# A change to a kernel

A Trainium2 kernel in raw Bass for eight cores. Each change is traced through the code before it is run; then its result is given, and at the end why.

## The inputs

From the reference program:

~~~python
D_MODEL = 1024
BATCH = 8
SEQ = 2048
DEPTH = 1
DEC_BATCH = 128
DEC_SEQ = 8
EPS = 1e-5
W_MIX = D_MODEL
W_CONV = W_MIX // 2
W_SSM = W_MIX - W_CONV
CONV_W = 3
SSM_H = 16
N_GROUPS = W_SSM // SSM_H
STATE_P = 64
D_FF = ((8 * D_MODEL // 3 + 255) // 256) * 256
def setup_inputs(seed: int = 0) -> dict:
    key = jax.random.key(seed)
    ks = jax.random.split(key, 26)
    nrm = jax.random.normal
    lam_im_base = math.pi * jnp.arange(STATE_P, dtype=jnp.float32)
    return {
        'x_prompt': nrm(ks[0], (BATCH, SEQ, D_MODEL), jnp.float32),
        'x_sample': nrm(ks[1], (DEC_BATCH, DEC_SEQ, D_MODEL), jnp.float32),
        'cache_conv': nrm(ks[2], (DEPTH, DEC_BATCH, CONV_W - 1, W_CONV), jnp.float32),
        'state_ssm_re': 0.5 * nrm(ks[3], (DEPTH, DEC_BATCH, N_GROUPS, STATE_P), jnp.float32),
        'state_ssm_im': 0.5 * nrm(ks[4], (DEPTH, DEC_BATCH, N_GROUPS, STATE_P), jnp.float32),
        'norm_mix': 1.0 + 0.02 * nrm(ks[5], (DEPTH, D_MODEL), jnp.float32),
        'w_in': nrm(ks[6], (DEPTH, D_MODEL, 3 * W_CONV + W_SSM), jnp.float32) * D_MODEL ** -0.5,
        'conv_w': nrm(ks[7], (DEPTH, CONV_W, W_CONV), jnp.float32) * CONV_W ** -0.5,
        'ssm_lam_re': -0.5 + 0.01 * nrm(ks[8], (DEPTH, N_GROUPS, STATE_P), jnp.float32),
        'ssm_lam_im': lam_im_base + 0.01 * nrm(ks[9], (DEPTH, N_GROUPS, STATE_P), jnp.float32),
        'ssm_log_dt': jax.random.uniform(ks[10], (DEPTH, N_GROUPS), jnp.float32,
                                         minval=math.log(1e-3), maxval=math.log(1e-1)),
        'ssm_b_re': nrm(ks[11], (DEPTH, N_GROUPS, STATE_P, SSM_H), jnp.float32) * (2 * SSM_H) ** -0.5,
        'ssm_b_im': nrm(ks[12], (DEPTH, N_GROUPS, STATE_P, SSM_H), jnp.float32) * (2 * SSM_H) ** -0.5,
        'ssm_c_re': nrm(ks[13], (DEPTH, N_GROUPS, SSM_H, STATE_P), jnp.float32) * STATE_P ** -0.5,
        'ssm_c_im': nrm(ks[14], (DEPTH, N_GROUPS, SSM_H, STATE_P), jnp.float32) * STATE_P ** -0.5,
        'ssm_d': nrm(ks[15], (DEPTH, W_SSM), jnp.float32),
        'w_glu': nrm(ks[16], (DEPTH, W_SSM, W_SSM), jnp.float32) * W_SSM ** -0.5,
        'b_glu': 0.01 * nrm(ks[17], (DEPTH, W_SSM), jnp.float32),
        'w_out': nrm(ks[18], (DEPTH, W_MIX, D_MODEL), jnp.float32) * W_MIX ** -0.5,
        'norm_ffn': 1.0 + 0.02 * nrm(ks[19], (DEPTH, D_MODEL), jnp.float32),
        'w_gate': nrm(ks[20], (DEPTH, D_MODEL, D_FF), jnp.float32) * D_MODEL ** -0.5,
        'w_up': nrm(ks[21], (DEPTH, D_MODEL, D_FF), jnp.float32) * D_MODEL ** -0.5,
        'w_down': nrm(ks[22], (DEPTH, D_FF, D_MODEL), jnp.float32) * D_FF ** -0.5,
        'norm_final': 1.0 + 0.02 * nrm(ks[23], (D_MODEL,), jnp.float32),
    }
~~~

## The kernel

This version passes the check below. Parts that the changes do not touch are left out, as marked.

~~~python
import math
from contextlib import ExitStack
from itertools import cycle
import numpy as np
import concourse.bass as bass
import concourse.mybir as mybir
from concourse.bass_utils import run_bass_kernel_spmd
F32 = mybir.dt.float32
BF16 = mybir.dt.bfloat16
AF = mybir.ActivationFunctionType
ALU = mybir.AluOpType
MUL, ADD, SUB = ALU.mult, ALU.add, ALU.subtract
NCORES = 8
D = 1024
DFF = 2816
NF = 22
EPS = 1e-5
NPOS = 2176
NTILE = 17
NC_ = 272
NCP = 256
INV2PI = 1.0 / (2.0 * math.pi)
TWO_PI = 6.2831845
MAGIC = 12582912.0
O_LR, O_LI, O_LD = 0, 16, 32
O_I9, O_DREP = 48, 64
NPT = 128
O_BR, O_BI, O_CR, O_CI = 128, 384, 640, 896
NPB = 1152
A_BG, A_CW, A_M, A_EPS, A_HPI, A_IOTA = 0, 4, 16, 18, 19, 20
NPA = 276
CH5 = [(lo, min(lo + 436, NPOS)) for lo in range(0, NPOS, 436)]
W_ORDER = [12, 13, 14, 15, 8, 4, 9, 5, 0, 10, 6, 1, 11, 7, 2, 3]
NWI = 6
SLOT = {m: n % NWI for n, m in enumerate(W_ORDER)}
class Sig:
    def __init__(self, sem, at, known):
        self.sem = sem
        self.at = at
        self.known = known
        self.n = 0
    def up(self, key, by=1):
        self.n += by
        self.at[key] = self.n
        return by
    def __call__(self, key):
        return self.sem, self.at[key] if self.known else 1
class Banks:
    def __init__(self):
        self.holder = [None] * 8
        self.of = {}
    def turn(self, b, key, sig, by):
        was = self.holder[b]
        self.holder[b] = (sig, by)
        self.of[key] = b
        return [] if was is None else [was[0](was[1])]
def build_nc():
    counts = {}
    program(counts, False)
    return program(counts, True)
def program(counts, known):
    nc = bass.Bass("TRN2", target_bir_lowering=False)
    dt_in = lambda n, s: nc.dram_tensor(n, s, F32, kind="ExternalInput").ap()
    dt_out = lambda n, s: nc.dram_tensor(n, s, F32, kind="ExternalOutput").ap()
# ... lines 65 to 69 left out
    g1_d = dt_in("g1", [D])
    g2_d = dt_in("g2", [D])
    g3_d = dt_in("g3", [D])
    win_d = dt_in("win", [16, 128, 1024])
# ... lines 74 to 81 left out
    x1_s = nc.dram_tensor("x1_s", [NPOS, D], F32, kind="Internal").ap()
    with ExitStack() as st, nc.allow_non_contiguous_dma(reason="small param layouts"):
        base = (nc.sbuf_base + 63) // 64 * 64
        room = nc.sbuf_usable_end - base - 64
        st.enter_context(nc.sbuf_tensor("slab", [128, room // 4], F32))
        T = lambda name, off, shape, dt=F32: nc.alloc_sbuf_tensor_at(name, list(shape), dt, offset=base + off)
        PSUM = st.enter_context(nc.psum_tensor("PSUM", [128, 8, 512], F32))
        def sig(name):
            return Sig(st.enter_context(nc.semaphore("s_" + name)), counts.setdefault(name, {}), known)
        XT = T("XT", 0, [128, 8, NPOS], BF16)
        MIX = [T("MIX%d" % k, 34816 + k * 4352, [128, NPOS], BF16) for k in range(8)]
        UB = [T("UB%d" % j, 69632 + j * 4352, [128, NPOS], BF16) for j in range(4)]
        BLT = T("BLT", 87040, [128, 4, 8, 2, 128], BF16)
        WOUT = [T("WOUT%d" % k, o, [128, D], BF16) for k, o in enumerate(
            (133888, 135936, 137984, 140032, 162560 + 4 * 2048, 162560 + 5 * 2048, 162560 + 2 * 2048, 112128))]
        VX = [T("VX%d" % i, 103424 + i * 10880, [128, 10, NC_]) for i in range(2)]
        XR = [T("XR%d" % i, o, [128, D]) for i, o in enumerate((
# ... lines 99 to 101 left out
        XN = [T("XN%d" % i, o, [128, D], BF16) for i, o in enumerate((119808, 121856, 158944, 192384))]
        ZR = [T("Z%d" % i, 125184 + i * 4352, [128, 2, 4, NC_], BF16) for i in range(2)]
        IDF = T("IDF", 123904, [128, 2, 128])
        G1B = T("G1B", 125184, [128, D])
        BDR = T("BDR", 67584, [128, 16, 32])
        NBDI = T("NBDI", 61472 + 2048, [128, 16, 32])
        COS = [T("COS%d" % i, 133888 + i * 8192, [128, 4, NCP]) for i in range(2)]
        SIN = [T("SIN%d" % i, 133888 + i * 8192 + 4096, [128, 4, NCP]) for i in range(2)]
# ... lines 110 to 112 left out
        PARP = T("PARP", 152320, [128, NPB - NPT])
        WIN = [T("WIN%d" % i, 162560 + i * 2048, [128, 8, 128], BF16) for i in range(NWI)]
        WGLU = T("WGLU", 162560, [128, 4, 512], BF16)
        KT = T("KT", 174848, [128, 4, 8, 128], BF16)
        CH = T("CH", 183040, [128, 16, 8, 2, 32], BF16)
        CA = [T("CA0", 60928, [128, 8, NC_])] * 3 + [T("CA3", 103424, [128, 8, NC_])]
        ZN = T("ZN", 150272 + 8192, [128, 2, 16, 16])
        GT = [T("GT%d" % i, 125184 + i * 1024, [128, 436], BF16) for i in range(4)]
        G2B = T("G2B", 69632, [128, D])
        JNK0 = T("JNK0", 67584, [128, D], BF16)
        PB = [T("PB%d" % i, o, [128, 8, 16, 16]) for i, o in enumerate((133888, 142080, 87040, 95232))]
        TB = [T("TB%d" % i, o, [128, 4112], BF16) for i, o in enumerate((53248, 183040))]
        CLR = T("CLR", 34816, [128, 16, 9, 16])
        CLI = T("CLI", 34816 + 9216, [128, 16, 9, 16])
        CLP = T("CLP", 143104, [128, 16, 9, 16])
        q_off = [61472]
        m_off = [199424]
        def qt(name, n=256):
            t = T(name, q_off[0], [128, n])
            q_off[0] += n * 4
            return t
        def mt(name, shape, dt=F32):
            n = 2 if dt == BF16 else 4
            for s in shape[1:]:
                n *= s
            t = T(name, m_off[0], shape, dt)
            m_off[0] = (m_off[0] + n + 31) // 32 * 32
            return t
        bbr, bbi, qb, qd = (qt(n) for n in ("bbr", "bbi", "qb", "qd"))
        PART = mt("PART", [128, NPT])
        PARA = mt("PARA", [128, NPA])
        H0 = mt("H0", [128, 2, 16, 16])
        XC = [mt("XC%d" % i, [128, 436]) for i in range(2)]
        CCH = mt("CCH", [128, 4, 2, 16])
        OSC = mt("OSC", [128, 4, 2, 17])
        IDB = mt("IDB", [128, 128], BF16)
        IDH = [T("IDH%d" % i, 65568 + 256 * i, [128, 128], BF16) for i in range(2)]
        SS = [mt("SS%d" % i, [128, NTILE]) for i in range(3)]
        RS = [mt("RS%d" % i, [128, NTILE]) for i in range(3)]
        L9R = mt("L9R", [128, 16, 9])
        L9I = mt("L9I", [128, 16, 9])
        RR = mt("RR", [128, 16])
        F8 = mt("F8", [128, 16])
        ZPO = mt("ZPO", [128, 2, 16])
# ... lines 157 to 159 left out
        ACT_ = [T("ACT%d" % f, 34816 + f * 4352, [128, NPOS], BF16) for f in range(NF)]
        WD = [T("WD%d" % f, 130560 + f * 2048, [128, D], BF16) for f in range(NF)]
        WGU = [T("WGU%d" % i, 175616 + i * 4096, [128, 2, 8, 128], BF16) for i in range(3)]
        SIL = [T("SIL%d" % i, 187904 + i * 1792, [128, 436]) for i in range(2)]
        G3B = T("G3B", 191488, [128, D])
        X1R = [T("X1R%d" % i, i * 4096, [128, D]) for i in range(4)]
        YO = [T("YO%d" % i, 16384 + i * 4096, [128, D]) for i in range(3)]
        JNK = T("JNK", 28672, [128, D], BF16)
        LDX = [sig("ldx%d" % i) for i in range(10)]
        LDX2 = [sig("ldx2_%d" % i) for i in range(8)]
        LDPT, LDPA, LDG1, LDPP, LDPC, LDH0, LDCC, LDG2, LDG3 = (
            sig(n) for n in ("ldpt", "ldpa", "ldg1", "ldpp", "ldpc", "ldh0", "ldcc", "ldg2", "ldg3"))
        LDW = [sig("ldw%d" % i) for i in range(NWI)]
        LDGLU, LDWO, LDWD = sig("ldglu"), sig("ldwo"), sig("ldwd")
        LDGU = [sig("ldgu%d" % i) for i in range(3)]
        STX = [sig("stx%d" % i) for i in range(8)]
        LDX1 = [sig("ldx1_%d" % i) for i in range(4)]
        STY = [sig("sty%d" % i) for i in range(3)]
        STO = sig("sto")
        TR, PJ, BTP, KTM, EP, ES, YP, GL, WO, GU, DN = (
            sig(n) for n in ("tr", "pj", "btp", "ktm", "ep", "es", "yp", "gl", "wo", "gu", "dn"))
        PA, SQ, RT, XTA, UBA, MKA, KTA, TBA, XCA, HAL, CAA, GEL, ZHA, SGA, SLA = (
            sig(n) for n in ("pa", "sq", "rt", "xta", "uba", "mka", "kta", "tba", "xca", "hal", "caa", "gel",
                             "zha", "sga", "sla"))
        PV, RCP, XNV, XTV, VXV, LV, TPV, MXV, ZNV, GTV, X1V, ACV, Y1V, YOV, KTV, TBV = (
            sig(n) for n in ("pv", "rcp", "xnv", "xtv", "vxv", "lv", "tpv", "mxv", "znv", "gtv", "x1v",
                             "acv", "y1v", "yov", "ktv", "tbv"))
        PP, CHP = (sig(n) for n in ("pp", "chp"))
        BK = Banks()
        pt_ = lambda o, n: PART[:, o:o + n]
        pp_ = lambda o, n: PARP[:, o - NPT:o - NPT + n]
        HPI = PARA[:, A_HPI:A_HPI + 1]
        IOTA = PARA[:, A_IOTA:A_IOTA + NCP]
        M_ = [PARA[:, A_M:A_M + 1], PARA[:, A_M + 1:A_M + 2]]
# ... lines 194 to 199 left out
        tbo = lambda r: TB[r][:, 16:].rearrange("p (m c) -> p m c", c=32)[:, :, 0:16]
        pbo = lambda n: PB[n][:, :, :, :].rearrange("p q a h -> p (q a) h")
        b8 = lambda t: w16(t).unsqueeze(1).to_broadcast([128, 8, 16, 16])
        b16 = lambda t: t[:, :].unsqueeze(2).to_broadcast([128, 16, 16])
        h16 = lambda o: pp_(o, 256).rearrange("p (a h) -> p a h", h=16)
        w16 = lambda t: t[:, :].rearrange("p (a h) -> p a h", h=16)
        c4 = lambda o: h16(o).unsqueeze(2).to_broadcast([128, 16, 9, 16])
        l4 = lambda t: t[:, :, :].unsqueeze(3).to_broadcast([128, 16, 9, 16])
        kv = lambda b: PSUM[:, b, :].rearrange("p (j s h) -> p j s h", j=4, s=8)
        idf, idg = IDF[:, 0, :], IDF[:, 1, :]
        caf = [t[:, :, :].rearrange("p s c -> p (s c)") for t in CA]
        flat = lambda v: v[:, :, :].rearrange("p s c -> p (s c)")
        xt_sig = lambda ci, t, hh: XTV if hh == 1 and (ci == 1 or t % 2) else XTA
        ub_sig = lambda j: UBA
        last_q = lambda t: min(q for q in range(5) if CH5[q][1] >= (t + 1) * 128)
        need_t = lambda q: (CH5[q][1] + 127) // 128
        def tensor(e):
            eight = cycle(range(8))
            four = cycle(range(4))
            def tr(ci, t):
                i = t % 4
                e.wait_ge(*XNV((ci, t)))
                if ci == 0 and t == 0:
                    e.wait_ge(*PP("idb"))
                for hh in range(2):
                    b = next(eight)
                    for w in BK.turn(b, ("tr", ci, t, hh), xt_sig(ci, t, hh), (ci, t, hh)):
                        e.wait_ge(*w)
                    for kk in range(4):
                        k = hh * 4 + kk
                        mm = e.matmul(PSUM[:, b, kk * 128:(kk + 1) * 128], lhsT=XN[i][:, k * 128:(k + 1) * 128],
                                      rhs=IDB[:, :], start=True, stop=True)
                    mm.then_inc(TR.sem, TR.up((ci, t, hh)))
            def xt_ready(ci, q):
                t = need_t(q) - 1
                e.wait_ge(*XTA((ci, t, 0)))
                e.wait_ge(*xt_sig(ci, t, 1)((ci, t, 1)))
                if t > 0:
                    e.wait_ge(*xt_sig(ci, t - 1, 1)((ci, t - 1, 1)))
            def proj(ring, m, q, by, key):
                lo, hi = CH5[q]
                i = SLOT[m]
                b = next(ring)
                if q == 0:
                    e.wait_ge(*LDW[i](m))
                for w in BK.turn(b, ("pj", m, q), by, key):
                    e.wait_ge(*w)
                for k in range(8):
                    mm = e.matmul(PSUM[:, b, 0:hi - lo], lhsT=WIN[i][:, k, :], rhs=XT[:, k, lo:hi],
                                  start=(k == 0), stop=(k == 7))
                mm.then_inc(PJ.sem, PJ.up((m, q)))
            def cx(j, q):
                proj(four, 8 + j, q, XCA, (j, q))
                proj(four, 4 + j, q, VXV, (j, q))
            def bm(j):
                e.wait_ge(*TPV((j, 0)))
                for q in range(5):
                    proj(four, j, q, MXV, (j, q))
            def e_prompt(j):
                e.wait_ge(*MKA((j, 3)))
                e.wait_ge(*ub_sig(j)((j, 4)))
                for k in range(4):
                    for w in BK.turn(4 + k, ("e", j, k), LV, ("s2", j, k // 2)):
                        e.wait_ge(*w)
                for ri in range(2):
                    for s in range(8):
                        for k in range(4):
                            mm = e.matmul(PSUM[:, 4 + k, ri * NCP:(ri + 1) * NCP],
                                          lhsT=BLT[32 * k:32 * k + 32, j, 7 - s, ri, :],
                                          rhs=UB[j][32 * k:32 * k + 32, s * NC_:s * NC_ + NCP],
                                          start=(s == 0), stop=(s == 7), tile_position=(32 * k, 0),
                                          skip_group_check=True)
                mm.then_inc(EP.sem, EP.up(j))
            def e_sample():
                for k in range(4):
                    for w in BK.turn(4 + k, ("es", k), ZNV, "last"):
                        e.wait_ge(*w)
                for j in range(4):
                    for ri in range(2):
                        col = (ri * 4 + j) * 16
                        for s in range(8):
                            for k in range(4):
                                mm = e.matmul(PSUM[:, 4 + k, col:col + 16],
                                              lhsT=BLT[32 * k:32 * k + 32, j, 7 - s, ri, :],
                                              rhs=UB[j][32 * k:32 * k + 32, s * NC_ + NCP:(s + 1) * NC_],
                                              start=(s == 0), stop=(s == 7), tile_position=(32 * k, 0),
                                              skip_group_check=True)
                mm.then_inc(ES.sem, ES.up("es"))
            def b_table(j, ring):
                e.wait_ge(*PV("tb1"))
# ... lines 290 to 301 left out
            def k_table():
                b = next(four)
                for w in BK.turn(b, "kt", KTA, "last"):
                    e.wait_ge(*w)
# ... lines 306 to 314 left out
                mm.then_inc(KTM.sem, KTM.up("kt"))
            def y_out(j, ring):
                z = ZR[j % 2]
                e.wait_ge(*LV(("p1", j, 1)))
                e.wait_ge(*ZHA(("h", j)))
                if j == 0:
                    e.wait_ge(*KTA("last"))
                    e.wait_ge(*CHP("last"))
                for s in range(8):
                    b = next(ring)
                    for w in BK.turn(b, ("y", j, s), GEL, (j, s)):
                        e.wait_ge(*w)
                    for tau in range(s + 1):
                        e.matmul(PSUM[:, b, 0:NC_], lhsT=KT[:, j, tau, :],
                                 rhs=UB[j][:, (s - tau) * NC_:(s - tau + 1) * NC_], start=(tau == 0), stop=False,
                                 skip_group_check=True)
                    for ri in range(2):
                        for k in range(4):
                            mm = e.matmul(PSUM[32 * k:32 * k + 32, b, 0:NC_], lhsT=CH[:, 4 * j + k, s, ri, :],
                                          rhs=z[:, ri, k, :], start=False, stop=(ri == 1),
                                          tile_position=(0, 32 * k), skip_group_check=True)
                    mm.then_inc(YP.sem, YP.up((j, s)))
            def glu(q):
                lo, hi = CH5[q]
                e.wait_ge(*GEL((3, (hi - 1) // NC_)))
                for m in range(4):
                    b = next(eight)
                    for w in BK.turn(b, ("gl", q, m), SGA, (q, m)):
                        e.wait_ge(*w)
                    for k in range(4):
                        mm = e.matmul(PSUM[:, b, 0:hi - lo], lhsT=WGLU[:, k, m * 128:(m + 1) * 128],
                                      rhs=MIX[4 + k][:, lo:hi], start=(k == 0), stop=(k == 3))
                    mm.then_inc(GL.sem, GL.up((q, m)))
            def w_out(t):
                e.wait_ge(*GTV((last_q(t), 3)))
                for half in range(2):
                    b = next(eight)
                    for w in BK.turn(b, ("wo", t, half), X1V, (t, half)):
                        e.wait_ge(*w)
                    for k in range(8):
                        mm = e.matmul(PSUM[:, b, :], lhsT=MIX[k][:, t * 128:(t + 1) * 128],
                                      rhs=WOUT[k][:, half * 512:(half + 1) * 512], start=(k == 0), stop=(k == 7))
                    mm.then_inc(WO.sem, WO.up((t, half)))
# ... lines 358 to 387 left out
                xt_ready(0, q)
                for j in range(4):
                    proj(eight, 12 + j, q, ub_sig(j), (j, q))
            b_table(0, eight)
            e_prompt(0)
            k_table()
            for q in range(5):
                cx(0, q)
                if q < 3:
                    b_table(q + 1, four)
            for i in range(4):
                if i:
                    bm(i - 1)
                    y_out(i - 1, four)
                if i < 3:
                    for q in range(4):
                        cx(i + 1, q)
                    e_prompt(i + 1)
                    cx(i + 1, 4)
            e_sample()
            y_out(3, four)
            bm(3)
            e.wait_ge(*LDGLU(3))
            for q in range(5):
                glu(q)
            e.wait_ge(*LDWO(6))
            for t in range(NTILE):
                w_out(t)
                if t >= 3:
                    tr(1, t - 3)
            tr(1, 14)
            gate_up(0, 0)
            tr(1, 15)
            gate_up(0, 1)
            tr(1, 16)
            for q in range(2, 5):
                gate_up(0, q)
            for f in range(1, NF):
                for q in range(5):
                    gate_up(f, q)
            for t in range(NTILE):
                down(t)
        def scalar(e):
            def sq(ci, t, x, junk):
                e.activation(out=junk, in_=x, func=AF.Square, accum_out=SS[ci][:, t:t + 1]).then_inc(
                    SQ.sem, SQ.up((ci, t)))
            def rt(ci, t, n):
                e.wait_ge(*SQ((ci, t + n - 1)))
                e.activation(out=RS[ci][:, t:t + n], in_=SS[ci][:, t:t + n], func=AF.Sqrt, scale=1.0 / D,
                             bias=PARA[:, A_EPS:A_EPS + 1]).then_inc(RT.sem, RT.up((ci, t)))
            def sq0(t):
                e.wait_ge(*LDX[t % 10](("x", t)))
                if t:
                    e.wait_ge(*SQ((0, t - 1)))
                sq(0, t, XR[t % 10][:, :], JNK0[:, :])
            def xt(ci, t, hh):
                b = BK.of["tr", ci, t, hh]
                e.wait_ge(*TR((ci, t, hh)))
                e.copy(out=XT[:, hh * 4:hh * 4 + 4, t * 128:(t + 1) * 128],
                       in_=PSUM[:, b, :].rearrange("p (k c) -> p k c", k=4)).then_inc(XTA.sem, XTA.up((ci, t, hh)))
            def xts(ci, t):
                for hh in range(2):
                    if xt_sig(ci, t, hh) is XTA:
                        xt(ci, t, hh)
            def ub(j, q):
                lo, hi = CH5[q]
                b = BK.of["pj", 12 + j, q]
                e.wait_ge(*PJ((12 + j, q)))
                e.copy(out=UB[j][:, lo:hi], in_=PSUM[:, b, 0:hi - lo]).then_inc(UBA.sem, UBA.up((j, q)))
            def ubs(q):
                for j in range(4):
                    ub(j, q)
            def mask(j, g):
                b = BK.of["bt", j, g]
                e.wait_ge(*BTP((j, g)))
                if (j, g) == (0, 0):
                    e.wait_ge(*PV("tb1"))
                e.copy(out=BLT[:, j, 2 * g:2 * g + 2, :, :].rearrange("p q r s -> p (q r s)"),
                       in_=PSUM[:, b, :]).then_inc(MKA.sem, MKA.up((j, g)))
            def masks(j):
                for g in range(4):
                    mask(j, g)
            def angles(j):
                if j < 2:
                    e.wait_ge(*PV("cli" if j else "tb0"))
                if j >= 2:
                    e.wait_ge(*LV(("sm", j - 2, 1)))
                for k in range(4):
                    pr = 4 * j + k
                    e.activation(out=SIN[j % 2][:, k, :], in_=IOTA, func=AF.Copy, scale=F8[:, pr:pr + 1]).then_inc(
                        TBA.sem, TBA.up(("a", j, k)))
            def sines(j):
                c, s = t3(COS[j % 2]), t3(SIN[j % 2])
                e.wait_ge(*TBV(("t", j)))
                e.activation(out=c, in_=s, func=AF.Abs).then_inc(TBA.sem, TBA.up(("abs", j)))
                e.wait_ge(*TBA(("abs", j)))
                e.activation(out=c, in_=c, func=AF.Sin, scale=-TWO_PI, bias=HPI).then_inc(TBA.sem, TBA.up(("cos", j)))
                e.activation(out=s, in_=s, func=AF.Sin, scale=TWO_PI).then_inc(TBA.sem, TBA.up(("sin", j)))
            def xc(j, q):
                lo, hi = CH5[q]
                b = BK.of["pj", 8 + j, q]
                e.wait_ge(*PJ((8 + j, q)))
                if (j, q) > (0, 1):
                    e.wait_ge(*VXV((j, q - 2) if q >= 2 else (j - 1, q + 3)))
                e.copy(out=XC[(5 * j + q) % 2][:, 0:hi - lo], in_=PSUM[:, b, 0:hi - lo]).then_inc(
                    XCA.sem, XCA.up((j, q)))
            def halo(j):
                v = VX[j % 2]
                e.wait_ge(*VXV((j, 4)))
                e.copy(out=v[:, 0:2, 1:NCP], in_=v[:, 8:10, 0:NCP - 1]).then_inc(HAL.sem, HAL.up(("h", j)))
                e.mul(out=v[:, 0:2, 0:1], in_=PARA[:, 0:2].unsqueeze(2), mul=0.0).then_inc(HAL.sem, HAL.up(("z", j)))
                e.copy(out=v[:, 0:2, NCP:NC_], in_=CCH[:, j, :, :]).then_inc(HAL.sem, HAL.up(("c", j)))
                e.copy(out=OSC[:, j, :, :], in_=v[:, 8:10, NCP - 1:NC_]).then_inc(HAL.sem, HAL.up(("o", j)))
            def tap(j):
                if j == 0:
                    e.wait_ge(*BTP((3, 3)))
                    e.wait_ge(*KTM("kt"))
                elif j < 3:
                    e.wait_ge(*MXV((j - 1, 4)))
                else:
                    e.wait_ge(*TPV((2, 0)))
                    e.wait_ge(*HAL(("o", 2)))
                e.activation(out=caf[j], in_=flat(VX[j % 2])[:, 2 * NC_:], func=AF.Copy,
                             scale=PARA[:, A_CW + 3 * j + 2:A_CW + 3 * j + 3]).then_inc(CAA.sem, CAA.up(j))
            def z_const(i):
                e.mul(out=ZR[i][:, :, :, 0:1], in_=PARA[:, 0:8].rearrange("p (a b c) -> p a b c", a=2, b=4),
                      mul=0.0).then_inc(ZHA.sem, ZHA.up(("c", i)))
            def z_h0(j):
                if j >= 2:
                    e.wait_ge(*YP((j - 2, 7)))
                e.copy(out=ZR[j % 2][:, :, :, NCP:NC_], in_=H0[:, :, 4 * j:4 * j + 4, :]).then_inc(
                    ZHA.sem, ZHA.up(("h", j)))
            def gelu(j):
                if j == 2:
                    e.wait_ge(*MXV((2, 4)))
                for s in range(8):
                    b = BK.of["y", j, s]
                    e.wait_ge(*YP((j, s)))
                    e.activation(out=MIX[4 + j][:, s * NC_:(s + 1) * NC_], in_=PSUM[:, b, 0:NC_],
                                 func=AF.Gelu_apprx_tanh).then_inc(GEL.sem, GEL.up((j, s)))
# ... lines 528 to 627 left out
                    xc(i + 1, 0)
                    xc(i + 1, 1)
                    if i:
                        z_h0(i + 1)
                    sines(i + 1)
                    xc(i + 1, 2)
                    xc(i + 1, 3)
            gelu(3)
            for q in range(5):
                lo, hi = CH5[q]
                for m in range(4):
                    b = BK.of["gl", q, m]
                    e.wait_ge(*GL((q, m)))
                    if q:
                        e.wait_ge(*GTV((q - 1, m)))
                    e.activation(out=GT[m][:, 0:hi - lo], in_=PSUM[:, b, 0:hi - lo], func=AF.Sigmoid,
                                 bias=PARA[:, A_BG + m:A_BG + m + 1]).then_inc(SGA.sem, SGA.up((q, m)))
            for t in range(NTILE):
                e.wait_ge(*X1V((t, 1)))
                if t >= 4:
                    e.wait_ge(*TR((1, t - 4, 1)))
                sq(1, t, X2[t % 8][:, :], XN[t % 4][:, :])
                rt(1, t, 1)
                if t >= 3:
                    xts(1, t - 3)
            def silu(f, q):
                lo, hi = CH5[q]
                n = 5 * f + q
                b = BK.of["gu", f, q, 0]
                e.wait_ge(*GU((f, q, 0)))
                if n >= 2:
                    e.wait_ge(*ACV(((n - 2) // 5, (n - 2) % 5)))
                e.activation(out=SIL[n % 2][:, 0:hi - lo], in_=PSUM[:, b, 0:hi - lo], func=AF.Silu).then_inc(
                    SLA.sem, SLA.up((f, q)))
            xts(1, 14)
            for q in range(5):
                silu(0, q)
                if q < 2:
                    xts(1, 15 + q)
# ... lines 667 to 673 left out
        def vector(e):
            def tt(o, a, b, op, key, *after):
                for k in after:
                    e.wait_ge(*PV(k))
                e.tensor_tensor(out=o, in0=a, in1=b, op=op).then_inc(PV.sem, PV.up(key))
            def rnd(o, a, key, *after):
                for k in after:
                    e.wait_ge(*PV(k))
                e.tensor_scalar(out=o, in0=a, scalar1=MAGIC, scalar2=MAGIC, op0=ADD, op1=SUB).then_inc(
                    PV.sem, PV.up(key))
            def less1(o, a, key, *after):
                for k in after:
                    e.wait_ge(*PV(k))
                e.tensor_scalar(out=o, in0=a, scalar1=-1.0, scalar2=None, op0=ADD).then_inc(PV.sem, PV.up(key))
            def quot0(p, lr, li, s0, s1):
                tt(s0, lr, lr, MUL, p + "s0")
                tt(s1, li, li, MUL, p + "s1")
                tt(s0, s0, s1, ADD, p + "s", p + "s1")
                e.wait_ge(*PV(p + "s"))
                e.reciprocal(out=s0, in_=s0).then_inc(PV.sem, PV.up(p + "r"))
            def quot1(p, nr, Li, lr, li, o_r, o_i, s0, s1, *after):
                tt(o_r, nr, lr, MUL, p + "a", p + "r", *after)
                tt(s1, Li, li, MUL, p + "b")
                tt(o_i, Li, lr, MUL, p + "e")
                tt(o_r, o_r, s1, ADD, p + "c", p + "b")
                tt(s1, nr, li, MUL, p + "f", p + "c")
                tt(o_r, o_r, s0, MUL, p + "qr", p + "c")
                tt(o_i, o_i, s1, SUB, p + "g", p + "f")
                tt(o_i, o_i, s0, MUL, p + "qi", p + "g")
            def rcp(ci, t, n):
                e.wait_ge(*RT((ci, t)))
                e.reciprocal(out=RS[ci][:, t:t + n], in_=RS[ci][:, t:t + n]).then_inc(RCP.sem, RCP.up((ci, t)))
            def xn0(t, n=2):
                rcp(0, t, n)
                e.wait_ge(*RCP((0, t)))
                for u in range(t, t + n):
                    if u == 0:
                        e.wait_ge(*LDG1(0))
                    if u >= 4:
                        e.wait_ge(*TR((0, u - 4, 1)))
                    e.scalar_tensor_tensor(out=XN[u % 4][:, :], in0=XR[u % 10][:, :], scalar=RS[0][:, u:u + 1],
                                           in1=G1B[:, :], op0=MUL, op1=MUL).then_inc(XNV.sem, XNV.up((0, u)))
            def xn1(t):
                rcp(1, t, 1)
                e.wait_ge(*RCP((1, t)))
                e.scalar_tensor_tensor(out=XN[t % 4][:, :], in0=X2[t % 8][:, :], scalar=RS[1][:, t:t + 1],
                                       in1=G2B[:, :], op0=MUL, op1=MUL).then_inc(XNV.sem, XNV.up((1, t)))
            def xt(ci, t):
                if xt_sig(ci, t, 1) is XTA:
                    return
                b = BK.of["tr", ci, t, 1]
                e.wait_ge(*TR((ci, t, 1)))
                e.tensor_copy(out=XT[:, 4:8, t * 128:(t + 1) * 128],
                              in_=PSUM[:, b, :].rearrange("p (k c) -> p k c", k=4)).then_inc(
                    XTV.sem, XTV.up((ci, t, 1)))
            def turn(j):
                e.wait_ge(*TBA(("a", j, 3)))
                e.tensor_scalar(out=t3(COS[j % 2]), in0=t3(SIN[j % 2]), scalar1=MAGIC, scalar2=MAGIC, op0=ADD,
                                op1=SUB).then_inc(TBV.sem, TBV.up(("r", j)))
            def unturn(j):
                e.wait_ge(*TBV(("r", j)))
                e.tensor_tensor(out=t3(SIN[j % 2]), in0=t3(SIN[j % 2]), in1=t3(COS[j % 2]), op=SUB).then_inc(
                    TBV.sem, TBV.up(("t", j)))
            def vx(j, q):
                lo, hi = CH5[q]
                b = BK.of["pj", 4 + j, q]
                e.wait_ge(*PJ((4 + j, q)))
                e.wait_ge(*XCA((j, q)))
                if j == 1 and q == 0:
                    e.wait_ge(*TR((0, 16, 1)))
                if j >= 2 and q == 0:
                    e.wait_ge(*HAL(("o", j - 2)))
                e.tensor_tensor(out=flat(VX[j % 2])[:, 2 * NC_ + lo:2 * NC_ + hi], in0=PSUM[:, b, 0:hi - lo],
                                in1=XC[(5 * j + q) % 2][:, 0:hi - lo], op=MUL).then_inc(VXV.sem, VXV.up((j, q)))
            def mix(j, q):
                lo, hi = CH5[q]
                b = BK.of["pj", j, q]
                if (j, q) == (0, 0):
                    e.wait_ge(*CHP("last"))
                e.wait_ge(*PJ((j, q)))
                e.tensor_tensor(out=MIX[j][:, lo:hi], in0=PSUM[:, b, 0:hi - lo], in1=caf[j][:, lo:hi],
                                op=MUL).then_inc(MXV.sem, MXV.up((j, q)))
            def taps(j, k):
                vf = flat(VX[j % 2])
                if k == 1:
                    e.wait_ge(*HAL(("c", j)))
                    e.wait_ge(*CAA(j))
                else:
                    e.wait_ge(*TPV((j, 1)))
                e.scalar_tensor_tensor(out=caf[j], in0=vf[:, k * NC_:k * NC_ + 8 * NC_],
                                       scalar=PARA[:, A_CW + 3 * j + k:A_CW + 3 * j + k + 1], in1=caf[j], op0=MUL,
                                       op1=ADD).then_inc(TPV.sem, TPV.up((j, k)))
            def scan_part(j, hk, part):
                c, s, z = COS[j % 2], SIN[j % 2], ZR[j % 2]
                ks = slice(2 * hk, 2 * hk + 2)
                cb = c[:, ks, :].unsqueeze(1).to_broadcast([128, 2, 2, NCP])
                sn = s[:, ks, :].unsqueeze(1).to_broadcast([128, 2, 2, NCP])
                ev = PSUM[:, 4 + 2 * hk:6 + 2 * hk, :].rearrange("p k (r c) -> p r k c", r=2)
                if part == 0:
# ... lines 773 to 787 left out
                if part == 2:
                    e.wait_ge(*LV(("b", j, hk)))
                    for ri in range(2):
                        for kk in range(2):
                            pr = 4 * j + 2 * hk + kk
                            e.tensor_tensor_scan(out=S1[:, ri, kk, :], data0=RR[:, pr:pr + 1].to_broadcast([128, NCP]),
                                                 data1=S3[:, ri, kk, :], initial=0.0, op0=MUL, op1=ADD).then_inc(
                                LV.sem, LV.up(("sc" if ri + kk == 2 else (ri, kk), j, hk)))
                if part == 3:
                    e.wait_ge(*LV(("sc", j, hk)))
                    e.tensor_tensor(out=f4(S2), in0=f4(S1), in1=cb, op=MUL).then_inc(LV.sem, LV.up(("cm", j, hk)))
                    e.tensor_tensor(out=f4(S3), in0=f4(S1), in1=sn, op=MUL).then_inc(LV.sem, LV.up(("sm", j, hk)))
                if part == 4:
# ... lines 801 to 806 left out
                    two = (((S2, 0), (S3, 1), SUB), ((S3, 0), (S2, 1), ADD))
                    for ri, (a, b, op) in enumerate(two):
                        e.tensor_tensor(out=z[:, ri, ks, 1:NCP], in0=a[0][:, a[1], :, 0:NCP - 1],
                                        in1=b[0][:, b[1], :, 0:NCP - 1], op=op).then_inc(
                            LV.sem, LV.up(("z%d" % ri, j, hk)))
                        e.tensor_tensor(out=ZPO[:, ri, 4 * j + 2 * hk:4 * j + 2 * hk + 2],
                                        in0=a[0][:, a[1], :, NCP - 1], in1=b[0][:, b[1], :, NCP - 1],
                                        op=op).then_inc(LV.sem, LV.up(("p%d" % ri, j, hk)))
            def first_half(i):
                scan_part(i, 0, 0)
                vx(i, 4)
                mix(i - 1, 0)
                mix(i - 1, 1)
                scan_part(i, 0, 1)
                mix(i - 1, 2)
                scan_part(i, 0, 2)
                mix(i - 1, 3)
                mix(i - 1, 4)
                scan_part(i, 0, 3)
                if i < 3:
# ... lines 827 to 830 left out
            def act(f, q):
                lo, hi = CH5[q]
                b = BK.of["gu", f, q, 1]
                if f == 12 and q == 0:
                    for u in range(10, 16):
                        e.wait_ge(*STX[u % 8](u))
                e.wait_ge(*GU((f, q, 1)))
                e.wait_ge(*SLA((f, q)))
                e.tensor_tensor(out=ACT_[f][:, lo:hi], in0=PSUM[:, b, 0:hi - lo],
                                in1=SIL[(5 * f + q) % 2][:, 0:hi - lo], op=MUL).then_inc(ACV.sem, ACV.up((f, q)))
# ... lines 841 to 917 left out
            vx(0, 4)
            for i in range(4):
                if i:
                    first_half(i)
                scan_part(i, 1, 0)
                scan_part(i, 1, 1)
                if i < 3:
                    vx(i + 1, 0)
                scan_part(i, 1, 2)
                if i < 3:
                    vx(i + 1, 1)
                scan_part(i, 1, 3)
                if i < 3:
                    taps(i, 1)
                    vx(i + 1, 2)
                scan_part(i, 1, 4)
                if i < 3:
                    taps(i, 0)
                    vx(i + 1, 3)
            es = PSUM[:, 4:8, 0:128].rearrange("p k (r j b) -> p r j k b", r=2, j=4)
            z4 = lambda ri: ZN[:, ri, :, :].rearrange("p (j k) b -> p j k b", j=4)
            l8 = lambda t: t[:, :, 8].unsqueeze(2).to_broadcast([128, 16, 16])
            s_a = S1[:, 0, 0, :].rearrange("p (a b) -> p a b", a=16)
            s_b = S1[:, 0, 1, :].rearrange("p (a b) -> p a b", a=16)
            e.wait_ge(*LV(("p1", 3, 1)))
            e.wait_ge(*ES("es"))
            for ri, (c0, c1, op) in enumerate(((L9R, L9I, SUB), (L9I, L9R, ADD))):
                if ri:
                    e.wait_ge(*ZNV(("s", 0)))
                e.tensor_tensor(out=s_a, in0=H0[:, 0, :, :], in1=l8(c0), op=MUL).then_inc(ZNV.sem, ZNV.up(("a", ri)))
                e.tensor_tensor(out=s_b, in0=H0[:, 1, :, :], in1=l8(c1), op=MUL).then_inc(ZNV.sem, ZNV.up(("b", ri)))
                e.wait_ge(*ZNV(("b", ri)))
                e.tensor_tensor(out=ZN[:, ri, :, :], in0=s_a, in1=s_b, op=op).then_inc(ZNV.sem, ZNV.up(("s", ri)))
                e.wait_ge(*ZNV(("s", ri)))
                for j in range(4):
                    e.tensor_tensor(out=z4(ri)[:, j], in0=z4(ri)[:, j], in1=es[:, ri, j], op=ADD).then_inc(
                        ZNV.sem, ZNV.up("last" if (ri, j) == (1, 3) else (ri, j)))
            taps(3, 1)
            taps(3, 0)
            for q in range(5):
                mix(3, q)
            for q in range(5):
                lo, hi = CH5[q]
                e.wait_ge(*GL((q, 3)))
                for m in range(4):
                    e.wait_ge(*SGA((q, m)))
                    e.tensor_tensor(out=MIX[4 + m][:, lo:hi], in0=MIX[4 + m][:, lo:hi], in1=GT[m][:, 0:hi - lo],
                                    op=MUL).then_inc(GTV.sem, GTV.up((q, m)))
            e.wait_ge(*LDG2(0))
            for t in range(NTILE):
                x = X2[t % 8]
                e.wait_ge(*LDX2[t % 8](t))
                for half in range(2):
                    b = BK.of["wo", t, half]
                    xs = x[:, half * 512:(half + 1) * 512]
                    e.wait_ge(*WO((t, half)))
                    e.tensor_tensor(out=xs, in0=PSUM[:, b, :], in1=xs, op=ADD).then_inc(X1V.sem, X1V.up((t, half)))
                if t:
                    xn1(t - 1)
                if t >= 3:
# ... lines 978 to 1002 left out
        def gpsimd(e):
            def load_win(n):
                i, m = n % NWI, W_ORDER[n]
                if n >= NWI:
                    e.wait_ge(*PJ((W_ORDER[n - NWI], 4)))
                e.dma_start(out=WIN[i][:, :, :].rearrange("p k c -> p (k c)"), in_=win_d[m]).then_inc(
                    LDW[i].sem, LDW[i].up(m, 16))
            def load_gu(f):
                if f >= 3:
                    e.wait_ge(*GU((f - 3, 4, 1)))
                e.dma_start(out=WGU[f % 3][:, :, :, :].rearrange("p a k c -> p (a k c)"), in_=wgu_d[f]).then_inc(
                    LDGU[f % 3].sem, LDGU[f % 3].up(f, 16))
            def load_wd(f):
                e.dma_start(out=WD[f][:, :], in_=wd_d[f]).then_inc(LDWD.sem, LDWD.up(f, 16))
            def load_wout(k):
                e.dma_start(out=WOUT[k][:, :], in_=wout_d[k]).then_inc(LDWO.sem, LDWO.up(k, 16))
# ... lines 1019 to 1070 left out
            for i in range(4):
# ... lines 1072 to 1080 left out
                if i == 2:
# ... lines 1082 to 1088 left out
                    e.wait_ge(*HAL(("o", 2)))
                    e.wait_ge(*TPV((2, 0)))
                    load_wout(7)
            e.wait_ge(*YP((3, 7)))
# ... lines 1093 to 1096 left out
            load_gu(2)
            e.wait_ge(*STO(0))
            e.wait_ge(*TR((1, 14, 1)))
            e.wait_ge(*XNV((1, 16)))
# ... lines 1101 to 1107 left out
        def sync(e):
            def load_x(t):
                if t >= 10:
                    e.wait_ge(*XNV((0, t - 10)))
                e.dma_start(out=XR[t % 10][:, :], in_=x_d[t * 128:(t + 1) * 128, :]).then_inc(
                    LDX[t % 10].sem, LDX[t % 10].up(("x", t), 16))
            def load_x2(t):
                e.dma_start(out=X2[t % 8][:, :], in_=x_d[t * 128:(t + 1) * 128, :]).then_inc(
                    LDX2[t % 8].sem, LDX2[t % 8].up(t, 16))
            def load_x1(t):
                e.dma_start(out=X1R[t % 4][:, :], in_=x1_s[t * 128:(t + 1) * 128, :]).then_inc(
                    LDX1[t % 4].sem, LDX1[t % 4].up(t, 16))
            load_x(0)
            load_x(1)
            e.dma_start(out=G1B[:, :], in_=g1_d.partition_broadcast(128)).then_inc(LDG1.sem, LDG1.up(0, 16))
            load_x(2)
            load_x(3)
            e.dma_start(out=PARP[:, 0:512], in_=parb_d[:, NPT:O_CR]).then_inc(LDPP.sem, LDPP.up(0, 16))
            for t in range(4, NTILE):
                load_x(t)
            e.dma_start(out=PARP[:, 512:1024], in_=parb_d[:, O_CR:NPB]).then_inc(LDPC.sem, LDPC.up(0, 16))
            e.dma_start(out=H0[:, :, :, :].rearrange("p a b c -> p (a b c)"), in_=h0_d).then_inc(
                LDH0.sem, LDH0.up(0, 16))
            e.dma_start(out=CCH[:, :, :, :].rearrange("p a b c -> p (a b c)"), in_=cch_d).then_inc(
                LDCC.sem, LDCC.up(0, 16))
            e.wait_ge(*LV(("sm", 3, 1)))
            load_x2(0)
            load_x2(1)
            e.wait_ge(*MXV((3, 4)))
            e.wait_ge(*HAL(("o", 3)))
            e.dma_start(out=conv_o, in_=OSC[:, :, :, :].rearrange("p a b c -> p (a b c)")).then_inc(
                STO.sem, STO.up(1, 16))
            e.wait_ge(*LV(("p1", 3, 1)))
            e.dma_start(out=zp_o, in_=ZPO[:, :, :].rearrange("p a b -> p (a b)")).then_inc(STO.sem, STO.up(2, 16))
            e.wait_ge(*ZNV("last"))
            e.dma_start(out=zn_o, in_=ZN[:, :, :, :].rearrange("p a b c -> p (a b c)")).then_inc(
                STO.sem, STO.up(0, 16))
            e.dma_start(out=G2B[:, :], in_=g2_d.partition_broadcast(128)).then_inc(LDG2.sem, LDG2.up(0, 16))
            for t in range(2, 8):
                load_x2(t)
            for t in range(NTILE):
                e.wait_ge(*X1V((t, 1)))
                e.dma_start(out=x1_s[t * 128:(t + 1) * 128, :], in_=X2[t % 8][:, :]).then_inc(
                    STX[t % 8].sem, STX[t % 8].up(t, 16))
                if t >= 2 and t + 6 < NTILE:
                    e.wait_ge(*STX[(t - 2) % 8](t - 2))
                    e.wait_ge(*XNV((1, t - 2)))
                    load_x2(t + 6)
            e.wait_ge(*TR((1, 15, 1)))
            e.dma_start(out=G3B[:, :], in_=g3_d.partition_broadcast(128)).then_inc(LDG3.sem, LDG3.up(0, 16))
            for t in range(9, NTILE):
                e.wait_ge(*STX[t % 8](t))
            e.wait_ge(*GU((NF - 1, 4, 1)))
            for t in range(3):
                load_x1(t)
            for t in range(NTILE):
                if t + 3 < NTILE:
                    if t:
                        e.wait_ge(*YOV(t - 1))
# ... lines 1167 to 1170 left out
            for t in range(NTILE - 3, NTILE):
                e.wait_ge(*STY[t % 3](t))
            e.wait_ge(*STO(0))
        with nc.Block() as block:
            block.tensor(tensor)
# ... lines 1176 to 1180 left out
_NC_CACHE = {}
def kernel(x_prompt, x_sample, cache_conv, state_ssm_re, state_ssm_im,
# ... lines 1183 to 1189 left out
    def pl(a):
        a = f(a).reshape((16, 2, 64) + np.shape(a)[3:])
        a = np.moveaxis(a, 0, 2)
        return a.reshape(128, -1)
# ... lines 1194 to 1200 left out
    parb = np.concatenate([
        pl(ssm_lam_re), pl(ssm_lam_im), ld_p, np.tile(np.arange(16, dtype=np.float32), (128, 1)),
# ... lines 1203 to 1256 left out
~~~

## The check

Each version is built for the chip and then run in the instruction-level simulator with its race detector on. The run must end, and the outputs must be finite and agree with the reference within bounds. A version can fail by a data race, a semaphore race, a deadlock, NaN or inf, wrong values, a read of memory that it has not written, or a refusal by the build. The simulator fills memory that was never written with NaN and refuses most reads of bytes that still belong to an earlier tile.

## Change 1, to the kernel above

~~~diff
--- before.py
+++ after.py
@@ -216,6 +216,7 @@
         def tensor(e):
             eight = cycle(range(8))
             four = cycle(range(4))
+            upper = cycle(range(4, 8))
             def tr(ci, t):
                 i = t % 4
                 e.wait_ge(*XNV((ci, t)))
@@ -251,9 +252,10 @@
             def cx(j, q):
                 proj(four, 8 + j, q, XCA, (j, q))
                 proj(four, 4 + j, q, VXV, (j, q))
-            def bm(j):
-                e.wait_ge(*TPV((j, 0)))
-                for q in range(5):
+            def bm(j, qs=range(5)):
+                if j < 3:
+                    e.wait_ge(*TPV((j, 0)))
+                for q in qs:
                     proj(four, j, q, MXV, (j, q))
             def e_prompt(j):
                 e.wait_ge(*MKA((j, 3)))
@@ -404,9 +406,10 @@
                         cx(i + 1, q)
                     e_prompt(i + 1)
                     cx(i + 1, 4)
+            bm(3, range(4))
+            y_out(3, upper)
             e_sample()
-            y_out(3, four)
-            bm(3)
+            bm(3, (4,))
             e.wait_ge(*LDGLU(3))
             for q in range(5):
                 glu(q)
@@ -644,6 +647,8 @@
                                  bias=PARA[:, A_BG + m:A_BG + m + 1]).then_inc(SGA.sem, SGA.up((q, m)))
             for t in range(NTILE):
                 e.wait_ge(*X1V((t, 1)))
+                if t == 2:
+                    e.wait_ge(*STO(0))
                 if t >= 4:
                     e.wait_ge(*TR((1, t - 4, 1)))
                 sq(1, t, X2[t % 8][:, :], XN[t % 4][:, :])
@@ -750,6 +755,8 @@
                 b = BK.of["pj", j, q]
                 if (j, q) == (0, 0):
                     e.wait_ge(*CHP("last"))
+                if (j, q) == (3, 0):
+                    e.wait_ge(*TPV((3, 0)))
                 e.wait_ge(*PJ((j, q)))
                 e.tensor_tensor(out=MIX[j][:, lo:hi], in0=PSUM[:, b, 0:hi - lo], in1=caf[j][:, lo:hi],
                                 op=MUL).then_inc(MXV.sem, MXV.up((j, q)))
@@ -934,13 +941,16 @@
                 if i < 3:
                     taps(i, 0)
                     vx(i + 1, 3)
+            taps(3, 1)
+            taps(3, 0)
+            for q in range(4):
+                mix(3, q)
             es = PSUM[:, 4:8, 0:128].rearrange("p k (r j b) -> p r j k b", r=2, j=4)
             z4 = lambda ri: ZN[:, ri, :, :].rearrange("p (j k) b -> p j k b", j=4)
             l8 = lambda t: t[:, :, 8].unsqueeze(2).to_broadcast([128, 16, 16])
             s_a = S1[:, 0, 0, :].rearrange("p (a b) -> p a b", a=16)
             s_b = S1[:, 0, 1, :].rearrange("p (a b) -> p a b", a=16)
             e.wait_ge(*LV(("p1", 3, 1)))
-            e.wait_ge(*ES("es"))
             for ri, (c0, c1, op) in enumerate(((L9R, L9I, SUB), (L9I, L9R, ADD))):
                 if ri:
                     e.wait_ge(*ZNV(("s", 0)))
@@ -948,14 +958,13 @@
                 e.tensor_tensor(out=s_b, in0=H0[:, 1, :, :], in1=l8(c1), op=MUL).then_inc(ZNV.sem, ZNV.up(("b", ri)))
                 e.wait_ge(*ZNV(("b", ri)))
                 e.tensor_tensor(out=ZN[:, ri, :, :], in0=s_a, in1=s_b, op=op).then_inc(ZNV.sem, ZNV.up(("s", ri)))
-                e.wait_ge(*ZNV(("s", ri)))
+            e.wait_ge(*ES("es"))
+            e.wait_ge(*ZNV(("s", 1)))
+            for ri in range(2):
                 for j in range(4):
                     e.tensor_tensor(out=z4(ri)[:, j], in0=z4(ri)[:, j], in1=es[:, ri, j], op=ADD).then_inc(
                         ZNV.sem, ZNV.up("last" if (ri, j) == (1, 3) else (ri, j)))
-            taps(3, 1)
-            taps(3, 0)
-            for q in range(5):
-                mix(3, q)
+            mix(3, 4)
             for q in range(5):
                 lo, hi = CH5[q]
                 e.wait_ge(*GL((q, 3)))
@@ -1133,8 +1142,14 @@
             e.wait_ge(*LV(("sm", 3, 1)))
             load_x2(0)
             load_x2(1)
+            e.wait_ge(*ES("es"))
+            e.dma_start(out=G2B[:, :], in_=g2_d.partition_broadcast(128)).then_inc(LDG2.sem, LDG2.up(0, 16))
+            for t in range(2, 6):
+                load_x2(t)
             e.wait_ge(*MXV((3, 4)))
             e.wait_ge(*HAL(("o", 3)))
+            load_x2(6)
+            load_x2(7)
             e.dma_start(out=conv_o, in_=OSC[:, :, :, :].rearrange("p a b c -> p (a b c)")).then_inc(
                 STO.sem, STO.up(1, 16))
             e.wait_ge(*LV(("p1", 3, 1)))
@@ -1142,9 +1157,6 @@
             e.wait_ge(*ZNV("last"))
             e.dma_start(out=zn_o, in_=ZN[:, :, :, :].rearrange("p a b c -> p (a b c)")).then_inc(
                 STO.sem, STO.up(0, 16))
-            e.dma_start(out=G2B[:, :], in_=g2_d.partition_broadcast(128)).then_inc(LDG2.sem, LDG2.up(0, 16))
-            for t in range(2, 8):
-                load_x2(t)
             for t in range(NTILE):
                 e.wait_ge(*X1V((t, 1)))
                 e.dma_start(out=x1_s[t * 128:(t + 1) * 128, :], in_=X2[t % 8][:, :]).then_inc(
~~~

### Trace

1. The hunks in order.
   - tensor: a new ring `upper` over banks 4–7.
   - tensor: `bm(j, qs)` waits TPV only for j < 3 and takes a list of q.
   - tensor tail: `bm(3, range(4))`, `y_out(3, upper)`, `e_sample()`, `bm(3, (4,))`; banks 0–7.
   - scalar: `STO(0)` wait at t == 2, before `sq(1, 2)` writes XN[2].
   - vector `mix`: TPV((3,0)) wait at (3,0).
   - vector tail: taps(3) and mix(3, 0..3) move before the ZN block, the ES wait moves below the H0 products, the `("s", ri)` waits become one, and mix(3,4) goes last.
   - sync: G2B and X2[2..5] load after ES, X2[6..7] after MXV((3,4)) and HAL(("o",3)); the old place after zn_o is removed.

2. Tensor tail, lower banks. The `four` ring last served `y_out(2, four)`, eight turns, so the four lower banks are held by GEL((2,4))..GEL((2,7)) in ring order. bm(3, q=0..3) takes those four with those waits. Its q = 0 projection waits `LDW[i](m)` for m = 3, slot 15 % 6 = 3. bm(3,4) is the next turn, on the bank of q = 0, whose holder is (MXV, (3,0)). It skips the LDW wait, but the earlier q = 0 wait on the same queue covers WIN[3]. No other use of the ring falls between. mix finds each bank through `BK.of["pj", 3, q]`, filled by the same turns.

3. Tensor tail, upper banks. y_out(3) takes 4,5,6,7,4,5,6,7. The first four turns wait LV(("s2",3,0 or 1)), the holders from e_prompt(3), and y_out first waits LV(("p1",3,1)) anyway. s = 4..7 wait GEL((3,0))..GEL((3,3)). e_sample's four turns wait GEL((3,4))..GEL((3,7)). gelu reads `BK.of["y", j, s]`, so it follows the new banks. After that the holders are (ZNV, "last"), which glu's `eight` ring waits for. Does gelu(3) on ScalarE meet TensorE in one bank? Each rewrite waits for that bank's GEL, and vector's lower reads at that time are in other banks.

4. Accumulation bits. e_sample's first matmul of each (j, ri) group in bank 4+k has start=(s==0) and its eight steps finish before the next group in that bank starts. The Trainium skill says a first-flag matmul clears the bits over the bank and the quadrants written, so leftovers of y_out do not enter. The four k tiles write four different banks, and the GEL waits separate them from y_out.

5. Removed TPV wait for j = 3. It protected `in1=caf[j]` in mix(3). The replacement is `e.wait_ge(*TPV((3, 0)))` in mix(3,0), after `taps(3, 0)` on the same queue; mix(3,1..4) follow it. The same-engine read-after-write hazard of VectorE is covered by that semaphore. MIX[3] at 47872 is not a PE operand until w_out.

6. Is there a cycle? Vector: scan_part(3,1,4), taps(3,1) needs HAL(("c",3)) and CAA(3), mix(3,0..3) needs PJ((3,0..3)), then ES, then PJ((3,4)). PE: PJ((3,q)) needs GEL((2,4..7)); y_out(3) needs LV(("p1",3,1)), which vector issues before taps; ES needs GEL((3,7)); PJ((3,4)) needs MXV((3,0)), which vector issues before the ES wait. ScalarE: tap(3) waits TPV((2,0)) and HAL(("o",2)), halo(3) waits VXV((3,4)) from first_half(3). gelu(3) waits only YP((3,s)). Some scalar loop lines are left out, but every printed wait there points to earlier work. The chain is acyclic.

7. gelu(3) against CA. MIX[6] starts at 60928, which is CA0 (60928..69632), and MIX[7] lies in it too. The readers of caf[0..2] end with mix(2,4), and gelu(2) waits MXV((2,4)). CA3 is at 103424 and is not touched by gelu, so mix(3,4) may run after gelu(3).

8. ZN block. Increments run (a,0),(b,0),(s,0),(a,1),(b,1),(s,1), then the adds. s_a and s_b are rewritten for ri = 1 after ZNV(("s",0)). The adds wait ES and ZNV(("s",1)), the larger value, so both ZN halves are complete. Each add touches its own j columns and "last" is the final count. `es` reads banks 4–7 only after ES, whose increment sits on the last matmul; matmuls complete in program order according to the Trainium skill.

9. YP((3,7)) used to imply ES on PE and no longer does. gpsimd waits YP((3,7)) and then has left-out lines before `load_gu(2)`. The destinations its printed loaders can name are WIN, WGU (175616..187904, over KT and CH), WD (130560..175616) and WOUT. e_sample reads BLT (87040..103424) and UB (69632..87040). WOUT[7] at 112128 is outside both. None of these buffers overlaps e_sample's operands. WIN[3], read later by bm(3,4), was also read after YP((3,7)) in the older order, and its bytes 168704..170752 lie in WD[18] and WD[19]; whether a left-out line touches those is not shown, though the older order put all five bm(3) projections after that event.

10. sync loads after ES. G2B is 69632..73728, inside UB[0]; its last readers are y_out(0) and e_sample, both complete at ES. X2's offsets are left out. act(12,0) waits STX for u = 10..15, which are X2[2..7], and ACT_[12] starts at 87040, so the printed code suggests that those six tiles lie in 87040..130560. Four tiles are 16384 bytes, exactly BLT, whose last reader is e_sample. Two more fit CA3/VX0 at 103424..112128, read by mix(3,4) and by nothing later. That matches MXV((3,4)) before `load_x2(6)`. If one of the 2..5 lay in S1 it would race with s_a, but ZN = 150272 + 8192 and the S tiles seem to sit around 150272, outside that range.

11. Waits lost with the moved loads. Formerly X2[2] was issued behind zn_o on the same queue; now it comes before. XN[2] = 158944..160992 overlaps ZN = 158464..160512, which zn_o reads. sq(1,2) writes XN[2] as junk. The new `e.wait_ge(*STO(0))` at t == 2 asks for 48: the three STO increments are keys 1, 2, 0 at 16, 32, 48, so all three DMAs have landed. vector's xn1(2) follows sq(1,2) through SQ, RT and RCP. XN[0], XN[1] and XN[3] lie outside ZN. Does sync reach zn_o without needing t == 2? It waits MXV((3,4)), HAL, LV and ZNV("last") only, all before w_out.

12. Remaining places. The two loads X2[6..7] wait both MXV((3,4)) and HAL(("o",3)). LDG2 and LDX2 keep one increment per key in the same slot order, and ES is raised once, so two waiters are harmless. `range(5)` as a default is reusable. New operands have the same shapes and memories as before.

13. Weighing. No fault follows from the printed lines. The riskiest new access is the load of X2[2..5] over bytes freed by e_sample, closed by the ES wait and the fit with BLT, although the offsets themselves are unseen. The next is XN[2] over ZN, closed by STO(0) = 48. The forecast is that the version passes.

Verdict before the run: it passes the check (chance of passing: 86 in 100).

### Result

The version passed the check. It also gave the right result on a Trainium2 chip.

## Why change 1 passed

A near version failed with a data race:

~~~text
RaceCondition: Single-core race (core 0)
READ(CA3_113) without proper synchronization with prior op WRITE(CA3_113) which is DVE instruction #240, but this READ is only synchronized with DVE instructions through #239.
Prior Instruction I-7183 : DVE TensorScalarPtr out=[dt.float32@CA3_113_set:[[2176, 128], [1, 2176]]] in=[dt.float32@VX1_66_set:[[2720, 128], [1, 2176]], dt.float32@PARA_135_set+13:[[276, 128], [1, 1]], dt.float32@CA3_113_set:[[2176, 128], [1, 2176]]] op0=AluOpType.mult reverse0=False op1=AluOpType.add reverse1=False apply_transpose=False is_tensor_scalar_addr=False is_scalar_tensor_tensor=True is_tensor_tensor_scan=False negate_second_output=False  update:S[s_tpv]++1
[cut]
~~~

From that version to this one:

~~~diff
--- before.py
+++ after.py
@@ -409,6 +409,6 @@
             bm(3, range(4))
             y_out(3, upper)
+            e_sample()
             bm(3, (4,))
-            e_sample()
             e.wait_ge(*LDGLU(3))
             for q in range(5):
@@ -648,4 +648,6 @@
             for t in range(NTILE):
                 e.wait_ge(*X1V((t, 1)))
+                if t == 2:
+                    e.wait_ge(*STO(0))
                 if t >= 4:
                     e.wait_ge(*TR((1, t - 4, 1)))
@@ -754,4 +756,6 @@
                 if (j, q) == (0, 0):
                     e.wait_ge(*CHP("last"))
+                if (j, q) == (3, 0):
+                    e.wait_ge(*TPV((3, 0)))
                 e.wait_ge(*PJ((j, q)))
                 e.tensor_tensor(out=MIX[j][:, lo:hi], in0=PSUM[:, b, 0:hi - lo], in1=caf[j][:, lo:hi],
@@ -940,5 +944,5 @@
             taps(3, 1)
             taps(3, 0)
-            for q in range(5):
+            for q in range(4):
                 mix(3, q)
             es = PSUM[:, 4:8, 0:128].rearrange("p k (r j b) -> p r j k b", r=2, j=4)
@@ -948,5 +952,4 @@
             s_b = S1[:, 0, 1, :].rearrange("p (a b) -> p a b", a=16)
             e.wait_ge(*LV(("p1", 3, 1)))
-            e.wait_ge(*ES("es"))
             for ri, (c0, c1, op) in enumerate(((L9R, L9I, SUB), (L9I, L9R, ADD))):
                 if ri:
@@ -956,8 +959,11 @@
                 e.wait_ge(*ZNV(("b", ri)))
                 e.tensor_tensor(out=ZN[:, ri, :, :], in0=s_a, in1=s_b, op=op).then_inc(ZNV.sem, ZNV.up(("s", ri)))
-                e.wait_ge(*ZNV(("s", ri)))
+            e.wait_ge(*ES("es"))
+            e.wait_ge(*ZNV(("s", 1)))
+            for ri in range(2):
                 for j in range(4):
                     e.tensor_tensor(out=z4(ri)[:, j], in0=z4(ri)[:, j], in1=es[:, ri, j], op=ADD).then_inc(
                         ZNV.sem, ZNV.up("last" if (ri, j) == (1, 3) else (ri, j)))
+            mix(3, 4)
             for q in range(5):
                 lo, hi = CH5[q]
~~~

The likeliest break is the read of `caf[3]` by `mix(3, q)`. In the kernel before the change, `bm(3)` waited `e.wait_ge(*TPV((j, 0)))` on TensorE. The waits on `PJ((3, q))` therefore carried the finish of `taps(3, 0)` back to VectorE. The change makes that wait conditional on `if j < 3`, so PJ((3, 0)) to PJ((3, 3)) no longer say anything about `taps(3, 0)`. The replacement is `e.wait_ge(*TPV((3, 0)))` in `mix`, at (3, 0), which also covers q = 1 to 4 behind it.

The near version lacks those two lines; its other differences put no wait between `taps(3, 0)` and `mix(3, 0)`. Its message names the prior write: a DVE TensorScalarPtr on CA3 with scalar `PARA+13`, input VX1 from offset 0 and an `s_tpv` increment. A_CW + 3·3 + 0 = 13, so this is `taps(3, 0)`, DVE #240. The reader was synchronized only through #239; the reader's own line is cut, and it is likely `mix(3, 0)`.

The deciding rule comes from the message: queue order on VectorE does not order a read after a write. The Trainium skill's VectorE page agrees that the drain does not make it safe. Its measured stale reads were of a `[P,1]` statistic used as the next op's scalar and of a tile's tail, whereas `mix(3, 0)` reads the first 436 columns as a tensor, so harm on a chip from the near version is not shown.

The trace in hindsight. Step 5 decided it: it found the dropped TPV wait, its replacement before `mix(3, 0)`, and the same-engine hazard. Step 11 is false in "ZNV("last") only": `sync` also waits `e.wait_ge(*ES("es"))` before reaching `zn_o`. ES is raised before `w_out` on TensorE, so no cycle follows. Its overlap (XN[2] 158944..160992, ZN 158464..160512) and STO(0) = 48 recount correctly.

Step 10 rested on left-out X2 and S offsets and inferred their places; step 9 rested on left-out `gpsimd` lines, and step 6 on left-out scalar lines. The simulator pass leaves no reported race or deadlock there, and the chip run gave the right result, but the offsets remain unprinted. The last step ranked the X2 loads and XN[2] as the riskiest accesses and did not name the CA3 read.

To carry over. When a wait is removed from one engine's producer, check whether another engine relied on it indirectly for its own earlier write; on VectorE a read after its own write needs a semaphore wait or an explicit drain even in one queue.
